# A change to a kernel

A Trainium2 kernel in Tile for eight cores. Each change is traced through the code before it is run; then its result is given, and at the end why.

## The inputs

From the reference program:

~~~python
D_MODEL = 1024
BATCH = 1
SEQ = 2048
DEPTH = 1
CTX_LEN = 256
GRID_W = 64
ROPE_THETA = 10000.0
Q_BLOCK = 128
LN_EPS = 1e-5
RMS_EPS = 1e-6
SUBLN_EPS = 1e-5
MLA_HEADS = 8
MLA_NOPE = 64
MLA_ROPE = 32
MLA_V = 64
MLA_Q_LORA = 384
MLA_KV_LORA = 256
MLA_WIDTH = MLA_HEADS * MLA_V
MLA_SCALE = (MLA_NOPE + MLA_ROPE) ** -0.5
DIFF_HEADS = 4
DIFF_HD = 64
DIFF_WIDTH = DIFF_HEADS * 2 * DIFF_HD
DIFF_SCALE = DIFF_HD ** -0.5
IN_SPLITS = (
    MLA_Q_LORA,
    MLA_KV_LORA,
    MLA_ROPE,
    MLA_WIDTH,
    DIFF_WIDTH,
    DIFF_WIDTH,
    DIFF_WIDTH,
    DIFF_WIDTH,
    2 * D_MODEL,
)
N_IN = sum(IN_SPLITS)
IN_OFFSETS = tuple(int(o) for o in np.cumsum(IN_SPLITS)[:-1])
ALPHA = (2 * DEPTH) ** 0.25
BETA = (8 * DEPTH) ** -0.25
kernel_name = "hybrid_mla_diffattn_dit_layer"
_drawn_inputs = setup_float32
def setup_float32(seed: int = 0) -> dict:
    key = jax.random.key(0)
    ks = jax.random.split(key, 20)
    nrm = lambda k, shape, s: jax.random.normal(k, shape, jnp.float32) * s
    L, D = DEPTH, D_MODEL
    return {
        "x": nrm(ks[0], (BATCH, SEQ, D), 1.0),
        "c": nrm(ks[1], (BATCH, D), 1.0),
        "ctx": nrm(ks[2], (BATCH, CTX_LEN, D), 1.0),
        "c_ctx": nrm(ks[3], (D,), 1.0),
        "w_mod": nrm(ks[4], (L, D, 3 * D), 0.5 * D ** -0.5),
        "b_mod": nrm(ks[5], (L, 3 * D), 0.01),
        "w_in": nrm(ks[6], (L, D, N_IN), D ** -0.5),
        "mla_q_norm": 1.0 + nrm(ks[7], (L, MLA_Q_LORA), 0.01),
        "mla_kv_norm": 1.0 + nrm(ks[8], (L, MLA_KV_LORA), 0.01),
        "w_uq": nrm(ks[9], (L, MLA_Q_LORA, MLA_HEADS * (MLA_NOPE + MLA_ROPE)), MLA_Q_LORA ** -0.5),
        "w_ukv": nrm(ks[10], (L, MLA_KV_LORA, MLA_HEADS * (MLA_NOPE + MLA_V)), MLA_KV_LORA ** -0.5),
        "diff_lambda": nrm(ks[11], (L, 4, DIFF_HD), 0.1),
        "diff_subln": 1.0 + nrm(ks[12], (L, 2 * DIFF_HD), 0.01),
        "w_oa": nrm(ks[13], (L, MLA_WIDTH, D), BETA * MLA_WIDTH ** -0.5),
        "w_ob": nrm(ks[14], (L, DIFF_WIDTH, D), BETA * DIFF_WIDTH ** -0.5),
        "w_out": nrm(ks[15], (L, D, D), BETA * D ** -0.5),
        "ln_g": 1.0 + nrm(ks[16], (L, D), 0.01),
        "ln_b": nrm(ks[17], (L, D), 0.01),
    }
def setup_float32(seed=0):
    import zlib
    import numpy as np
    out = dict(_drawn_inputs(seed))
    spreads = {}
    factors = {'ctx': 8.0,
     'c_ctx': 8.0,
     'b_mod': 8.0,
     'mla_q_norm': 8.0,
     'mla_kv_norm': 8.0,
     'w_uq': 8.0,
     'w_ukv': 6.794,
     'diff_lambda': 8.0,
     'diff_subln': 64.0,
     'w_oa': 6.748,
     'ln_g': 31.871,
     'ln_b': 32.84,
     'w_ob': 3.148}
    for name, (base, spread) in spreads.items():
        noise = np.random.default_rng([zlib.crc32(name.encode()), seed]).standard_normal(out[name].shape)
        drawn = base * np.exp(spread * noise) if base else spread * noise
        out[name] = __import__('jax').numpy.asarray(drawn.astype(out[name].dtype))
    for name, factor in factors.items():
        out[name] = (out[name] * factor).astype(out[name].dtype)
    return out
def setup_inputs():
    return {k: jnp.asarray(v).astype(jnp.bfloat16) for k, v in setup_float32(0).items()}
~~~

## The kernel

This version passes the check below. Parts that the changes do not touch are left out, as marked.

~~~python
import numpy as np
from contextlib import ExitStack
from concourse import mybir
import concourse.bass as bass
from concourse.kernels.custom_comms.mesh import tile_mesh_allgather_device, tile_mesh_alltoall_device
F32 = mybir.dt.float32
R32 = mybir.dt.float32r
BF = mybir.dt.bfloat16
ACT = mybir.ActivationFunctionType
ALU = mybir.AluOpType
AX = mybir.AxisListType
ALL = ("core_a", "core_b", "hbm")
GROUPS = [list(range(8))]
MLA_SCALE = 96.0 ** -0.5
DIFF_SCALE = 64.0 ** -0.5
ALPHA = 2.0 ** 0.25
def input_shard_spec():
    return {
        "x": (None, ALL, None),
        "w_mod": (None, None, ALL),
        "b_mod": (None, ALL),
    }
def _rope_rows(d_dim, half, tok):
    inv = 10000.0 ** (-np.arange(half, dtype=np.float64) / half)
    pos = [tok // 64, tok % 64]
    ang = np.zeros((d_dim, len(tok)))
    for d in range(d_dim):
        ang[d] = pos[d // (2 * half)] * inv[d % half]
    return np.cos(ang), np.sin(ang)
def _rope_perm(d_dim, half):
    p = np.zeros((d_dim, d_dim))
    for d in range(d_dim):
        if d % (2 * half) < half:
            p[d + half, d] = -1.0
        else:
            p[d - half, d] = 1.0
    return p
def kernel(tc, ins, outs):
    import ml_dtypes
# ... lines 40 to 43 left out
    for r in range(8):
# ... lines 45 to 47 left out
        td.append(np.tile(np.stack([cd, sd], 1)[:, :, None, :], (2, 1, 2, 1)))
        tq.append(np.tile(np.stack([cq_, sq_], 1), (4, 1, 1)))
# ... lines 50 to 55 left out
    cst_d = nc.inline_tensor(cst.astype(bf16), name="cst_d")
    w_in = ins["w_in"][0].rearrange("(k p) n -> p k n", p=128)
    E = mybir.EngineType
    with ExitStack() as st:
        per = st.enter_context(tc.sbuf_pool(name="per", bufs=1, side="left"))
        wgp = st.enter_context(tc.sbuf_pool(name="wgp", bufs=4, side="left"))
        wk = st.enter_context(tc.sbuf_pool(name="wk", bufs=2, side="left"))
        PE_ = tc.sbuf_pool(name="pe", bufs=1, side="right")
        pe = PE_.__enter__()
        WS = tc.sbuf_pool(name="wsm", bufs=3, side="right")
        wsm = WS.__enter__()
        PA = tc.sbuf_pool(name="pa", bufs=1, side="right")
        pa_ = PA.__enter__()
        PG = tc.psum_pool(name="psg0", bufs=8)
        psg0 = PG.__enter__()
        gen_pool = [psg0]
        MS = tc.manual_schedule(engines={E.PE, E.DVE, E.Activation, E.Pool, E.SP})
        MS.__enter__()
        pid = nc.sync.partition_id()
        pid_pe = nc.tensor.partition_id()
        pid_act = nc.scalar.partition_id()
        def gen(shape, dtype=F32, name="g"):
            return gen_pool[0].tile(shape, dtype, name=name, tag="g")
        def wtile(n, name="wg"):
            return wgp.tile([128, 8, n], BF, name=name, tag="wg")
        def stile(shape, name):
            return wsm.tile(shape, BF, name=name, tag="ws")
        def hold(t, src):
            nc.vector.tensor_copy(t, src)
        cin = per.tile([128, 2, 8], BF, name="cin")
        nc.sync.dma_start(out=cin[:, 0, :], in_=ins["c"][0].rearrange("(p k) -> p k", k=8))
        nc.sync.dma_start(out=cin[:, 1, :], in_=ins["c_ctx"].rearrange("(p k) -> p k", k=8))
        bm = per.tile([1, 384], BF, name="bm")
        nc.sync.dma_start(out=bm[:], in_=ins["b_mod"][0:1, :])
        wm = stile([128, 8, 384], "wm")
        nc.sync.dma_start(out=wm[:], in_=ins["w_mod"][0].rearrange("(p k) n -> p k n", k=8))
        xo = per.tile([128, 2, 1024], BF, name="xo")
        nc.sync.dma_start(out=xo[:], in_=ins["x"][0].rearrange("(i p) d -> p i d", p=128))
        cstb = per.tile([128, 3, 128], BF, name="cstb")
        nc.sync.dma_start(out=cstb[:], in_=cst_d[:, :, :])
        idb, prd = cstb[:, 0, :], cstb[:, 1, :]
        co = pa_.tile([128, 2, 1024], BF, name="co")
        nc.sync.dma_start(out=co[:], in_=ins["ctx"][0].rearrange("(i p) d -> p i d", p=128))
        QTd = per.tile([128, 2048], BF, name="QTd")
        KTd = per.tile([128, 2304], BF, name="KTd")
        Vd = per.tile([128, 18, 129], BF, name="Vd")
        QT = per.tile([97, 2048], R32, name="QT")
        KT = per.tile([97, 2304], R32, name="KT")
        Vm = per.tile([128, 18, 65], BF, name="Vm")
        onf = pe.tile([128, 768], F32, name="onf")
        nc.gpsimd.memset(onf[:], 1.0)
        one4 = per.tile([1, 2, 2], BF, name="one4")
        nc.vector.memset(one4[:], 0.0)
        nc.vector.memset(one4[:, :, 0:1], 1.0)
        onesb = per.tile([128, 128], BF, name="onesb")
        nc.vector.memset(onesb[:], 1.0)
        nc.vector.memset(Vd[:, 0:2, 128:129], 1.0)
        nc.vector.memset(Vm[:, 0:2, 64:65], 1.0)
        nc.vector.memset(QTd[64:128, :], 0.0)
        nc.vector.memset(KTd[64:128, :], 1.0)
        ones = pe.tile([128, 2], R32, name="ones")
        nc.vector.tensor_copy(ones[:], onf[:, 0:2])
        th = per.tile([128, 2, 8], F32, name="th")
        nc.scalar.activation(th[:], cin[:], ACT.Tanh, scale=0.5)
        s2 = per.tile([128, 2, 8], F32, name="s2")
        nc.vector.scalar_tensor_tensor(s2[:], th[:], 1.0, cin[:], op0=ALU.add, op1=ALU.mult)
        nc.vector.tensor_scalar(s2[:], s2[:], 0.5, None, op0=ALU.mult)
        sc = per.tile([128, 8, 2, 2], BF, name="sc")
        nc.vector.tensor_copy(sc[:, :, :, 0], s2[:].rearrange("p v k -> p k v"))
        nc.vector.tensor_tensor(sc[:, :, :, 1], s2[:].rearrange("p v k -> p k v"), sc[:, :, :, 0], op=ALU.subtract)
        for j in range(3):
            nc.vector.tensor_copy(KT[96:97, j * 768:(j + 1) * 768], onf[96:97, :])
        pm = gen([128, 3, 2, 2])
        for j in range(3):
# ... lines 130 to 132 left out
        m6 = per.tile([128, 3, 2], F32, name="m6")
        nc.vector.tensor_reduce(m6[:], pm[:], axis=AX.X, op=ALU.add)
        mod8 = per.tile([128, 8, 6], F32, name="mod8")
        tile_mesh_allgather_device(tc, mod8[:], m6[:].rearrange("p j v -> p (j v)"), "R p f -> S p R f", replica_groups=GROUPS)
        src = m6[0:1, 0, 0:1]
        qnb = pe.tile([128, 5], BF, name="qnb")
        wc1 = stile([128, 8, 288], "wc1")
        wc2 = stile([128, 8, 384], "wc2")
        tabd = pe.tile([128, 2, 2, 256], BF, name="tabd")
        tabq = pe.tile([128, 2, 256], F32, name="tabq")
# ... lines 143 to 156 left out
        idf = per.tile([128, 128], F32, name="idf")
        nc.vector.tensor_copy(idf[:], idb)
        prq = pe.tile([128, 128], R32, name="prq")
        nc.vector.tensor_copy(prq[:], cstb[:, 2, :])
        xT = pa_.tile([128, 2, 8, 128], BF, name="xT")
        cT = pa_.tile([128, 2, 8, 128], BF, name="cT")
# ... lines 163 to 172 left out
        mod = per.tile([128, 24, 2], F32, name="mod")
        nc.vector.tensor_copy(mod[:].rearrange("p b v -> p (b v)"), mod8[:].rearrange("p r s -> p (r s)"))
        nc.vector.tensor_scalar(mod[:, 8:16, :], mod[:, 8:16, :], 1.0, None, op0=ALU.add)
        wcR = pa_.tile([128, 8, 672], R32, name="wcR")
        hr = pa_.tile([128, 8, 512], R32, name="hr")
        hball = per.tile([128, 8, 512], BF, name="hball")
# ... lines 179 to 185 left out
        craw = pa_.tile([128, 2, 512], F32, name="craw")
# ... lines 187 to 193 left out
        for t in range(2):
            csq = wk.tile([128, 512], R32, name="csq", tag="w1")
# ... lines 196 to 198 left out
        kraw = pa_.tile([128, 256], R32, name="kraw")
# ... lines 200 to 204 left out
        qn = pe.tile([128, 5], F32, name="qn")
        nc.vector.tensor_copy(qn[:], qnb[:])
        cqR = pe.tile([128, 3, 256], R32, name="cqR")
        csqq = []
        for t in range(3):
# ... lines 210 to 212 left out
            csq = wk.tile([128, 256], R32, name="csq", tag=("w2", "w2", "w3")[t])
# ... lines 214 to 224 left out
        ka = pa_.tile([128, 256], F32, name="ka")
        kb = pa_.tile([128, 256], F32, name="kb")
        krs = pe.tile([128, 256], R32, name="krs")
        def rsqrt(dst, src, n, eps, t):
            I32 = mybir.dt.int32
            x = src
            if n is not None:
                nc.vector.tensor_scalar(t[1], src, 1.0 / n, eps, op0=ALU.mult, op1=ALU.add)
                x = t[1]
            nc.vector.tensor_scalar(dst.bitcast(I32), x.bitcast(I32), 1, None, op0=ALU.logical_shift_right)
            nc.vector.tensor_scalar(dst.bitcast(I32), dst.bitcast(I32), -1, 0x5F3759DF, op0=ALU.mult, op1=ALU.add)
            for _ in range(3):
                nc.vector.scalar_tensor_tensor(t[0], dst, -0.5, x, op0=ALU.mult, op1=ALU.mult)
                nc.vector.tensor_tensor(t[0], t[0], dst, op=ALU.mult)
                nc.vector.scalar_tensor_tensor(dst, t[0], 1.5, dst, op0=ALU.add, op1=ALU.mult)
        sK = pe.tile([64, 8, 256], BF, name="sK")
        sQ = pe.tile([64, 8, 256], BF, name="sQ")
        sV = pe.tile([128, 8, 2, 129], BF, name="sV")
        sMV = pe.tile([128, 8, 2, 65], BF, name="sMV")
        nc.gpsimd.memset(sV[:, :, :, 128:129], 1.0)
        nc.gpsimd.memset(sMV[:, :, :, 64:65], 1.0)
        def qk_mm(w, jj):
            pq_ = gen([128, 2, 256])
            for b in range(2):
                j = 2 * jj + b
                for k in range(8):
                    nc.tensor.matmul(pq_[:, b, :], w[:, k, j * 128:(j + 1) * 128], hball[:, k, 256:512], start=(k == 0), stop=(k == 7))
            qk = wk.tile([128, 2, 256], BF, name="qk", tag="w1")
            nc.scalar.copy(qk[:], pq_[:])
            t1 = wk.tile([128, 2, 256], BF, name="t1", tag="w2")
            nc.vector.tensor_tensor(t1[:], qk[:], tabd[:, 0], op=ALU.mult)
            return qk, t1, jj
        def qk_rope(st_, dst):
            qk, t1, jj = st_
            pr = gen([128, 2, 256])
            nc.tensor.matmul(pr[:], prd, qk[:], start=True, stop=True)
            t2 = wk.tile([128, 2, 256], BF, name="t2", tag="w3")
            nc.vector.tensor_tensor(t2[:], pr[:], tabd[:, 1], op=ALU.mult)
            for o in range(2):
                nc.vector.tensor_tensor(dst[:, 4 * jj + o:4 * jj + o + 3:2, :], t1[64 * o:64 * o + 64], t2[64 * o:64 * o + 64], op=ALU.add)
# ... lines 265 to 268 left out
        rc6 = pe.tile([128, 3, 6], F32, name="rc6")
# ... lines 270 to 275 left out
        for i in range(6):
            dg = pa_.tile([128, 128], F32, name=f"dgr{i}")
# ... lines 278 to 285 left out
        ckv = pe.tile([128, 2, 512], R32, name="ckv")
        for t in range(2):
            nc.vector.scalar_tensor_tensor(ckv[:, t, :], craw[:, t, :], qn[:, 3 + t:4 + t], rkv[:], op0=ALU.mult, op1=ALU.mult)
        rq = pe.tile([128, 256], F32, name="rq")
# ... lines 290 to 296 left out
        PS = tc.sbuf_pool(name="ps", bufs=1, side="right")
        ps_ = PS.__enter__()
        sMK = ps_.tile([64, 8, 256], R32, name="sMK")
        sMQ = ps_.tile([96, 8, 256], R32, name="sMQ")
        wcr = ps_.tile([128, 2, 128], R32, name="wcr")
        nc.scalar.copy(wcr[:], wukv[:, :, bass.ds(pid_act, 1), :].rearrange("p k o n -> p k (o n)"))
        wuqR = ps_.tile([128, 3, 768], R32, name="wuqR")
        wukvR = ps_.tile([128, 2, 1024], R32, name="wukvR")
# ... lines 305 to 309 left out
        for k in range(3):
            nc.gpsimd.tensor_copy(wuqR[:, k, 0:256].rearrange("p (h n) -> p h n", h=8), wuq[:, k, :, 64:96])
            nc.gpsimd.tensor_copy(wuqR[:, k, 256:768].rearrange("p (h n) -> p h n", h=8), wuq[:, k, :, 0:64])
        def v_mm(t):
            pv = gen([128, 4, 128])
            for k in range(8):
                nc.tensor.matmul(pv[:].rearrange("p a b -> p (a b)"), hball[:, k, 256 + t * 128:384 + t * 128], wdv[:, k, :], start=(k == 0), stop=(k == 7))
            nc.scalar.copy(sV[:, 0::2, t, 0:128], pv[:])
            nc.vector.tensor_copy(sV[:, 1::2, t, 0:128], pv[:])
        v_mm(0)
        qk_rope(b1, sQ)
        v_mm(1)
        def exchange(pairs):
            with tc.collective(replica_groups=GROUPS, shared_outs=[o for o, _ in pairs], sems=len(pairs)) as cc:
                for (o, i), sem in zip(pairs, cc.sems):
                    if len(i.shape) == 3:
                        cc.remote_dma_broadcast_einops(o, i, remote_sem=sem, rearrange="R p S f -> S p R f")
                    else:
                        cc.remote_dma_broadcast_einops(o, i, remote_sem=sem, repeat="R p f -> S p R f")
                for (o, _), sem in zip(pairs, cc.sems):
                    cc.wait_inc(sem, 16, acquire=[o])
# ... lines 331 to 333 left out
        for jj in range(2):
# ... lines 335 to 341 left out
        for t in range(2):
# ... lines 343 to 345 left out
            nc.scalar.copy(sMV[:, :, t, 0:64], pv[:])
        pr_ = gen([128, 2, 256])
        for b in range(2):
            for k in range(3):
                nc.tensor.matmul(pr_[:, b, :], wuqR[:, k, b * 128:(b + 1) * 128], cqR[:, k, :], start=(k == 0), stop=(k == 2))
        qraw = wk.tile([128, 2, 256], R32, name="qraw", tag="w1")
        nc.scalar.copy(qraw[:], pr_[:])
        rqt = ps_.tile([128, 2, 2, 256], F32, name="rqt")
# ... lines 354 to 356 left out
        ta = wk.tile([128, 2, 256], F32, name="ta", tag="w2")
        nc.vector.tensor_tensor(ta[:], qraw[:], rqt[:, 0], op=ALU.mult)
        pns = []
        for jj in range(2):
            pn = gen([128, 2, 256])
            for b in range(2):
                j = 2 * jj + b
                for k in range(3):
                    nc.tensor.matmul(pn[:, b, :], wuqR[:, k, 256 + j * 128:384 + j * 128], cqR[:, k, :], start=(k == 0), stop=(k == 2))
            pns.append(pn)
        prt = gen([128, 2, 256])
        nc.tensor.matmul(prt[:], prq[:], qraw[:], start=True, stop=True)
        for jj in range(2):
            for b in range(2):
                for o in range(2):
                    nc.vector.tensor_tensor(sMQ[0:64, 2 * (2 * jj + b) + o, :], pns[jj][64 * o:64 * o + 64, b, :], rq[64 * o:64 * o + 64], op=ALU.mult)
        tb = wk.tile([128, 2, 256], F32, name="tb", tag="w3")
        nc.vector.tensor_tensor(tb[:], prt[:], rqt[:, 1], op=ALU.mult)
        for hh in range(4):
            nc.vector.tensor_tensor(sMQ[64:96, hh:hh + 5:4, :], ta[32 * hh:32 * hh + 32], tb[32 * hh:32 * hh + 32], op=ALU.add)
        exchange([(KT[64:96, 256:2304].rearrange("d (r i) -> d r i", r=8), krs[64:96]),
                  (KT[0:64, 256:2304].rearrange("d (r i) -> d r i", r=8), sMK[:]),
                  (Vm[:, 2:18, :].rearrange("p (r t) d -> p r (t d)", r=8), sMV[:].rearrange("p h t d -> p h (t d)")),
                  (QT[0:96, :].rearrange("d (r i) -> d r i", r=8), sMQ[:])])
        pkc = gen([64, 256])
        for k in range(8):
            nc.tensor.matmul(pkc[:], wdk[:, k, bass.ds(pid_pe * 64, 64)], hball[:, k, 0:256], start=(k == 0), stop=(k == 7))
        nc.scalar.copy(KTd[0:64, 0:256], pkc[:])
        pv = gen([128, 2, 128])
        for i in range(2):
            for k in range(8):
                nc.tensor.matmul(pv[:, i, :], hball[:, k, i * 128:(i + 1) * 128], wdv[:, k, bass.ds((pid_pe // 2) * 128, 128)], start=(k == 0), stop=(k == 7))
        nc.scalar.copy(Vd[:, 0:2, 0:128], pv[:])
        pkn = gen([128, 256])
        for k in range(2):
            nc.tensor.matmul(pkn[:], wcr[:, k, :], ckv[:, k, 0:256], start=(k == 0), stop=(k == 1))
        nc.scalar.copy(KT[0:64, 0:256], pkn[0:64, :])
        pvm = gen([128, 2, 64])
        for i in range(2):
            for k in range(2):
                nc.tensor.matmul(pvm[:, i, :], ckv[:, k, i * 128:(i + 1) * 128], wcr[:, k, 64:128], start=(k == 0), stop=(k == 1))
        nc.scalar.copy(Vm[:, 0:2, 0:64], pvm[:])
        MS.__exit__(None, None, None)
        wgs = {}
        def gate_load(b):
            base = (672, 2720, 3232, 3744, 4256, 4768)[b]
            wgs[b] = wtile(512)
            hold(wgs[b][0:1, 0, 0:1], sV[0:1, 7, 1, 0:1] if b == 0 else wgs[b - 1][0:1, 7, 511:512])
            nc.sync.dma_start(out=wgs[b][:], in_=w_in[:, :, base:base + 512])
        gate_load(0)
        PS.__exit__(None, None, None)
        WS.__exit__(None, None, None)
        PE_.__exit__(None, None, None)
        PG.__exit__(None, None, None)
        p2 = st.enter_context(tc.sbuf_pool(name="p2", bufs=1, side="left"))
        pp = st.enter_context(tc.sbuf_pool(name="pp", bufs=3, side="left"))
        pst = st.enter_context(tc.psum_pool(name="pst", bufs=2))
        psa = st.enter_context(tc.psum_pool(name="psa", bufs=2))
        psg = st.enter_context(tc.psum_pool(name="psg", bufs=2))
        gen_pool[0] = psg
        gT = p2.tile([128, 8, 256], BF, name="gT")
        thT = p2.tile([128, 16, 256], BF, name="thT")
        def gate_unit(b, jj):
            pg = gen([128, 2, 256])
            for i in range(2):
                j = 2 * jj + i
                for k in range(8):
                    nc.tensor.matmul(pg[:, i, :], wgs[b][:, k, j * 128:(j + 1) * 128], hball[:, k, 256:512], start=(k == 0), stop=(k == 7))
            j0 = b * 4 + 2 * jj
            if b < 2:
                tg = wk.tile([128, 2, 256], F32, name="tg", tag="w2")
                nc.scalar.activation(tg[:], pg[:], ACT.Tanh, scale=0.5)
                nc.vector.scalar_tensor_tensor(gT[:, j0:j0 + 2, :], tg[:], 1.0, pg[:], op0=ALU.add, op1=ALU.mult)
            else:
                nc.scalar.activation(thT[:, j0 - 8:j0 - 6, :], pg[:], ACT.Tanh, scale=0.5)
        for b in range(1, 6):
            gate_load(b)
        fo = st.enter_context(tc.sbuf_pool(name="fo", bufs=1, side="right"))
        woab = fo.tile([128, 8, 1024], BF, name="woab")
        wout = fo.tile([128, 8, 1024], BF, name="wout")
        nc.sync.dma_start(out=woab[:, 4:8, :], in_=ins["w_ob"][0].rearrange("(k p) n -> p k n", p=128))
        nc.sync.dma_start(out=woab[:, 0:4, :], in_=ins["w_oa"][0].rearrange("(k p) n -> p k n", p=128))
        nc.sync.dma_start(out=wout[:], in_=ins["w_out"][0].rearrange("(k p) n -> p k n", p=128))
        sub = per.tile([128, 1], F32, name="sub")
        subb = per.tile([128, 1], BF, name="subb")
        nc.sync.dma_start(out=subb[:], in_=ins["diff_subln"][0].rearrange("(p o) -> p o", o=1))
        lng = fo.tile([128, 1024], BF, name="lng")
        lnb = fo.tile([128, 1024], BF, name="lnb")
        nc.sync.dma_start(out=lng[:], in_=ins["ln_g"][0].partition_broadcast(128))
        nc.sync.dma_start(out=lnb[:], in_=ins["ln_b"][0].partition_broadcast(128))
        dl = fo.tile([128, 4, 64], BF, name="dl")
        nc.sync.dma_start(out=dl[:].rearrange("p a b -> p (a b)"), in_=ins["diff_lambda"][0].rearrange("a b -> (a b)").partition_broadcast(128))
        nlam = per.tile([128, 1], F32, name="nlam")
        gbc = fo.tile([128, 1024], BF, name="gbc")
        def prep_lam():
            nc.vector.tensor_scalar(sub[:], subb[:], 0.5 * (1.0 - (0.8 - 0.6)), None, op0=ALU.mult)
            lp = fo.tile([128, 2, 64], F32, name="lp")
            nc.vector.tensor_tensor(lp[:], dl[:, 0::2, :], dl[:, 1::2, :], op=ALU.mult)
            ls = fo.tile([128, 2], F32, name="ls")
            nc.vector.tensor_reduce(ls[:], lp[:], axis=AX.X, op=ALU.add)
            le = fo.tile([128, 2], F32, name="le")
            nc.scalar.activation(le[:], ls[:], ACT.Exp)
            nc.vector.tensor_tensor(nlam[:], le[:, 1:2], le[:, 0:1], op=ALU.subtract)
            nc.vector.tensor_scalar(nlam[:], nlam[:], -(0.8 - 0.6), None, op0=ALU.add)
        def prep_wob(k):
            nc.vector.tensor_scalar(woab[:, 4 + k, :], woab[:, 4 + k, :], sub[:], None, op0=ALU.mult)
        def prep_gate(h):
            pgb = gen([128, 4, 128])
            for j in range(4):
                dg = wk.tile([128, 128], BF, name="dg")
                nc.vector.tensor_scalar(dg[:], idb, mod[:, 16 + h * 4 + j, 0:1], 0.5, op0=ALU.mult, op1=ALU.mult)
                nc.tensor.matmul(pgb[:, j, :], onesb[:], dg[:], start=True, stop=True)
            nc.vector.tensor_copy(gbc[:, h * 512:(h + 1) * 512], pgb[:].rearrange("p a b -> p (a b)"))
        def prep_wout(k):
            nc.vector.tensor_tensor(wout[:, k, :], wout[:, k, :], gbc[:], op=ALU.mult)
        def chunk(Q, rows, c):
            return Q[0:rows, :].rearrange("d (r p i) -> d p r i", r=8, p=2)[:, c // 2, 4 * (c % 2):4 * (c % 2) + 4, :]
        HD = dict(Q=QTd, K=KTd, mr=64, sr=128, V=Vd, dv=128, scale=DIFF_SCALE)
        HM = dict(Q=QT, K=KT, mr=96, sr=97, V=Vm, dv=64, scale=MLA_SCALE)
        nmt = {}
        def max_unit(H, c, qt):
            key = (H["dv"], c)
            if key not in nmt:
                nmt[key] = wk.tile([128, 4], F32, name="nm")
            nm = nmt[key]
            mx = wk.tile([128, 5], F32, name="mx")
            q0 = (4 * (c % 2) + qt) * 256 + (c // 2) * 128
            for g in range(5):
                n = 512 if g < 4 else 256
                pm_ = gen([128, 512])
                nc.tensor.matmul(pm_[:, 0:n], H["Q"][0:H["mr"], q0:q0 + 128], H["K"][0:H["mr"], g * 512:g * 512 + n], start=True, stop=True)
                nc.vector.tensor_reduce(mx[:, g:g + 1], pm_[:, 0:n], axis=AX.X, op=ALU.max)
            nc.vector.tensor_reduce(nm[:, qt:qt + 1], mx[:], axis=AX.X, op=ALU.max, negate=True)
        def max_end(H, c):
            nm = nmt[(H["dv"], c)]
            ptm = gen([1, 4, 128])
            for qt in range(4):
                nc.tensor.transpose(ptm[:, qt, :], nm[:, qt:qt + 1], idf[:])
            r = H["mr"]
            nc.vector.tensor_copy(chunk(H["Q"], r + 1, c)[r:r + 1], ptm[:])
        oD = [p2.tile([128, 8, 128], BF, name=f"oD{p}") for p in range(2)]
        oM = [p2.tile([128, 8, 64], BF, name=f"oM{p}") for p in range(2)]
        rD = [p2.tile([128, 8, 128], BF, name=f"rD{p}") for p in range(2)]
        rM = [p2.tile([128, 8, 64], BF, name=f"rM{p}") for p in range(2)]
        fs = {}
        def norm_d(p):
            od = fo.tile([128, 4, 128], F32, name="od")
            nc.vector.scalar_tensor_tensor(od[:], rD[p][:, 1::2, :], nlam[:], rD[p][:, 0::2, :], op0=ALU.mult, op1=ALU.add)
            sq = fo.tile([128, 4, 128], F32, name="sq")
            nc.vector.tensor_tensor(sq[:], od[:], od[:], op=ALU.mult)
            ms = fo.tile([128, 4], F32, name="ms")
            nc.vector.tensor_reduce(ms[:], sq[:], axis=AX.X, op=ALU.add)
            mt = fo.tile([128, 3, 4], F32, name="mt")
            rsqrt(mt[:, 2], ms[:], 128.0, 1e-5, (mt[:, 0], mt[:, 1]))
            odn = fo.tile([128, 4, 128], BF, name=f"odn{p}")
            for h in range(4):
                nc.vector.tensor_scalar(odn[:, h, :], od[:, h, :], mt[:, 2, h:h + 1], None, op0=ALU.mult)
            fs["odn", p] = odn
        def trans(p, m):
            if m == 0:
                fs["oT", p] = fo.tile([128, 8, 128], BF, name=f"oT{p}")
            oT = fs["oT", p]
            ptt = gen([128, 4, 128], BF)
            lo = 4 - 4 * m
            for t in range(4):
                src = fs["odn", p][:, t, :] if m == 0 else rM[p][:, 2 * t:2 * t + 2, :].rearrange("p a b -> p (a b)")
                nc.tensor.transpose(ptt[:, t, :], src, idb)
            nc.vector.tensor_tensor(oT[:, lo:lo + 4, :], ptt[:], gT[:, lo:lo + 4, p * 128:(p + 1) * 128], op=ALU.mult)
        def branch(p, m, h):
            if (m, h) == (0, 0):
                fs["ub", p] = fo.tile([128, 8, 128], BF, name=f"ub{p}")
                fs["uT", p] = fo.tile([128, 8, 128], BF, name=f"uT{p}")
            oT, ub, uT = fs["oT", p], fs["ub", p], fs["uT", p]
            lo = 4 - 4 * m
            pa = gen([128, 4, 128])
            for j in range(4):
                dc = (h * 4 + j) * 128
                for k in range(4):
                    nc.tensor.matmul(pa[:, j, :], woab[:, lo + k, dc:dc + 128], oT[:, lo + k, :], start=(k == 0), stop=(k == 3))
            hs = slice(h * 4, h * 4 + 4)
            if m == 0:
                nc.vector.scalar_tensor_tensor(ub[:, hs, :], thT[:, 8 + h * 4:12 + h * 4, p * 128:(p + 1) * 128], 1.0, pa[:], op0=ALU.add, op1=ALU.mult)
            else:
                ua = fo.tile([128, 4, 128], BF, name="ua")
                nc.vector.scalar_tensor_tensor(ua[:], thT[:, hs, p * 128:(p + 1) * 128], 1.0, pa[:], op0=ALU.add, op1=ALU.mult)
                nc.vector.tensor_tensor(uT[:, hs, :], ua[:], ub[:, hs, :], op=ALU.add)
        og = fo.tile([128, 8, 1024], BF, name="og")
        def zhalf(p, h):
            if h == 0:
                fs["z"] = fo.tile([128, 1024], F32, name="z")
                fs["zs"] = fo.tile([128, 12], F32, name="zs")
            z, zs, uT = fs["z"], fs["zs"], fs["uT", p]
            zq = fo.tile([128, 512], BF, name="zq")
            pz = gen([128, 512])
            for j in range(8):
                nc.tensor.matmul(pz[:], uT[:, j, :], wout[:, j, h * 512:(h + 1) * 512], start=(j == 0), stop=(j == 7))
            nc.vector.scalar_tensor_tensor(z[:, h * 512:(h + 1) * 512], xo[:, p, h * 512:(h + 1) * 512], ALPHA, pz[:], op0=ALU.mult, op1=ALU.add, accum_out=zs[:, h:h + 1])
            nc.scalar.activation(zq[:], z[:, h * 512:(h + 1) * 512], ACT.Square, accum_out=zs[:, 2 + h:3 + h])
        def lnorm(p):
            z, zs = fs["z"], fs["zs"]
            nc.vector.tensor_tensor(zs[:, 4:5], zs[:, 0:1], zs[:, 1:2], op=ALU.add)
            nc.vector.tensor_scalar(zs[:, 4:5], zs[:, 4:5], 1.0 / 1024, None, op0=ALU.mult)
            nc.vector.tensor_tensor(zs[:, 5:6], zs[:, 2:3], zs[:, 3:4], op=ALU.add)
            nc.vector.tensor_tensor(zs[:, 6:7], zs[:, 4:5], zs[:, 4:5], op=ALU.mult)
            nc.vector.scalar_tensor_tensor(zs[:, 7:8], zs[:, 5:6], 1.0 / 1024, zs[:, 6:7], op0=ALU.mult, op1=ALU.subtract)
            rsqrt(zs[:, 8:9], zs[:, 7:8], 1.0, 1e-5, (zs[:, 9:10], zs[:, 10:11]))
            zn = fo.tile([128, 1024], BF, name="zn")
            nc.vector.tensor_scalar(zn[:], z[:], zs[:, 4:5], zs[:, 8:9], op0=ALU.subtract, op1=ALU.mult)
            nc.vector.tensor_tensor(zn[:], zn[:], lng[:], op=ALU.mult)
            nc.vector.tensor_tensor(zn[:], zn[:], lnb[:], op=ALU.add)
            tile_mesh_allgather_device(tc, og[:], zn[:], "R p f -> S p R f", replica_groups=GROUPS)
            nc.sync.dma_start(out=out[0].rearrange("(r a i) d -> a i r d", r=8, a=2)[p], in_=og[:])
        chunks = [(HD, c) for c in range(4)] + [(HM, c) for c in range(4)]
        U = lambda f, *a: (lambda: f(*a))
        fill = [[] for _ in range(8)]
        for n in range(8):
            if n < 7:
                H, c = chunks[n + 1]
                fill[n] += [U(max_unit, H, c, qt) for qt in range(4)] + [U(max_end, H, c)]
        for i, (b, jj) in enumerate([(b, jj) for b in range(1, 6) for jj in range(2)]):
            fill[(0, 0, 1, 1, 2, 2, 3, 3, 4, 4)[i]].append(U(gate_unit, b, jj))
        fill[2] += [prep_lam] + [U(prep_wob, k) for k in range(4)]
        fill[4] += [U(norm_d, 0), U(prep_gate, 0), U(prep_gate, 1)] + [U(prep_wout, k) for k in range(8)]
        fill[5] += [U(norm_d, 1)]
        fill[5] += [U(trans, p, 0) for p in range(2)] + [U(branch, p, 0, h) for p in range(2) for h in range(2)]
        fill[7] += [U(trans, 0, 1), U(branch, 0, 1, 0), U(branch, 0, 1, 1), U(zhalf, 0, 0), U(zhalf, 0, 1), U(lnorm, 0)]
        groups = [(n, g) for n in range(8) for g in range(9)]
        pts = {}
        pos = {}
        def s_group(i):
            n, g = groups[i]
            H, c = chunks[n]
            ps = pst.tile([128, 2, 4, 128], F32, name="ps")
            for j in range(2):
                kt = 2 * g + j
                nc.tensor.matmul(ps[:, j], H["K"][0:H["sr"], kt * 128:(kt + 1) * 128], chunk(H["Q"], H["sr"], c), start=True, stop=True)
            pts[i] = pp.tile([128, 2, 4, 128], BF, name="pt")
            nc.scalar.activation(pts[i][:], ps[:], ACT.Exp, scale=H["scale"])
        def pv_group(i):
            n, g = groups[i]
            H, c = chunks[n]
            dv = H["dv"]
            per_bank = 4 if dv == 64 else 2
            if g == 0:
                pos[n] = [psa.tile([128, per_bank, dv + 1], F32, name="po") for _ in range(4 // per_bank)]
            pt = pts.pop(i)
            for j in range(2):
                kt = 2 * g + j
                for qt in range(4):
                    nc.tensor.matmul(pos[n][qt // per_bank][:, qt % per_bank, :], pt[:, j, qt, :], H["V"][:, kt, :],
                                     start=(kt == 0 and qt % per_bank == 0), stop=(kt == 17), skip_group_check=True)
            if g < 8:
                return
            rc = wk.tile([128, 4], F32, name="rc")
            for bk in range(4 // per_bank):
                nc.vector.reciprocal(rc[:, bk * per_bank:(bk + 1) * per_bank], pos[n][bk][:, :, dv])
            for qt in range(4):
                po = pos[n][qt // per_bank][:, qt % per_bank, 0:dv]
                r = 4 * (c % 2) + qt
                if dv == 128:
                    nc.vector.tensor_scalar(oD[c // 2][:, r, :], po, rc[:, qt:qt + 1], None, op0=ALU.mult)
                else:
                    nc.vector.tensor_scalar(oM[c // 2][:, r, :], po, rc[:, qt:qt + 1], 0.5, op0=ALU.mult, op1=ALU.mult)
            if c % 2 == 1:
                o, r = (oD, rD) if dv == 128 else (oM, rM)
                tile_mesh_alltoall_device(tc, r[c // 2][:], o[c // 2][:], replica_groups=GROUPS)
        gate_unit(0, 0)
        for qt in range(4):
            max_unit(HD, 0, qt)
        max_end(HD, 0)
        gate_unit(0, 1)
        s_group(0)
        for i, (n, g) in enumerate(groups):
            if i + 1 < len(groups):
                s_group(i + 1)
            u = fill[n]
            for f in u[len(u) * g // 8:len(u) * (g + 1) // 8]:
                f()
            pv_group(i)
        trans(1, 1)
        for h in range(2):
            branch(1, 1, h)
        for h in range(2):
            zhalf(1, h)
        lnorm(1)
~~~

## The check

Each version is built for the chip and then run in the instruction-level simulator with its race detector on. The run must end, and the outputs must be finite and agree with the reference within bounds. A version can fail by a data race, a semaphore race, a deadlock, NaN or inf, wrong values, a read of memory that it has not written, or a refusal by the build. The simulator fills memory that was never written with NaN and refuses most reads of bytes that still belong to an earlier tile. Tile gives a tile its slot at its first write; tiles of one tag take their slots in the order in which the code first writes them, while other ready work may be reordered; a deadlock over slots is found when the kernel is built.

## Change 1, to the kernel above

~~~diff
--- before.py
+++ after.py
@@ -69,8 +69,7 @@
         PG = tc.psum_pool(name="psg0", bufs=8)
         psg0 = PG.__enter__()
         gen_pool = [psg0]
-        MS = tc.manual_schedule(engines={E.PE, E.DVE, E.Activation, E.Pool, E.SP})
-        MS.__enter__()
+        st.enter_context(tc.manual_schedule(engines={E.PE, E.DVE, E.Activation, E.Pool, E.SP}))
         pid = nc.sync.partition_id()
         pid_pe = nc.tensor.partition_id()
         pid_act = nc.scalar.partition_id()
@@ -396,13 +395,15 @@
             for k in range(2):
                 nc.tensor.matmul(pvm[:, i, :], ckv[:, k, i * 128:(i + 1) * 128], wcr[:, k, 64:128], start=(k == 0), stop=(k == 1))
         nc.scalar.copy(Vm[:, 0:2, 0:64], pvm[:])
-        MS.__exit__(None, None, None)
         wgs = {}
+        scr = per.tile([1, 16], BF, name="scr")
+        def after(i, src):
+            nc.sync.dma_start(out=scr[0:1, i:i + 1], in_=src)
         def gate_load(b):
             base = (672, 2720, 3232, 3744, 4256, 4768)[b]
             wgs[b] = wtile(512)
-            hold(wgs[b][0:1, 0, 0:1], sV[0:1, 7, 1, 0:1] if b == 0 else wgs[b - 1][0:1, 7, 511:512])
             nc.sync.dma_start(out=wgs[b][:], in_=w_in[:, :, base:base + 512])
+        after(0, sV[0:1, 7, 1, 0:1])
         gate_load(0)
         PS.__exit__(None, None, None)
         WS.__exit__(None, None, None)
@@ -429,14 +430,24 @@
                 nc.vector.scalar_tensor_tensor(gT[:, j0:j0 + 2, :], tg[:], 1.0, pg[:], op0=ALU.add, op1=ALU.mult)
             else:
                 nc.scalar.activation(thT[:, j0 - 8:j0 - 6, :], pg[:], ACT.Tanh, scale=0.5)
-        for b in range(1, 6):
-            gate_load(b)
         fo = st.enter_context(tc.sbuf_pool(name="fo", bufs=1, side="right"))
         woab = fo.tile([128, 8, 1024], BF, name="woab")
         wout = fo.tile([128, 8, 1024], BF, name="wout")
+        for b in range(1, 4):
+            after(b, wgs[b - 1][0:1, 7, 511:512])
+            gate_load(b)
+        after(4, wgs[3][0:1, 7, 511:512])
         nc.sync.dma_start(out=woab[:, 4:8, :], in_=ins["w_ob"][0].rearrange("(k p) n -> p k n", p=128))
+        after(5, woab[0:1, 7, 1023:1024])
+        gate_load(4)
+        after(6, wgs[4][0:1, 7, 511:512])
         nc.sync.dma_start(out=woab[:, 0:4, :], in_=ins["w_oa"][0].rearrange("(k p) n -> p k n", p=128))
-        nc.sync.dma_start(out=wout[:], in_=ins["w_out"][0].rearrange("(k p) n -> p k n", p=128))
+        after(7, woab[0:1, 3, 1023:1024])
+        gate_load(5)
+        after(8, wgs[5][0:1, 7, 511:512])
+        for i in range(2):
+            nc.sync.dma_start(out=wout[:, 4 * i:4 * i + 4, :], in_=ins["w_out"][0].rearrange("(k p) n -> p k n", p=128)[:, 4 * i:4 * i + 4, :])
+            after(9 + i, wout[0:1, 4 * i + 3, 1023:1024])
         sub = per.tile([128, 1], F32, name="sub")
         subb = per.tile([128, 1], BF, name="subb")
         nc.sync.dma_start(out=subb[:], in_=ins["diff_subln"][0].rearrange("(p o) -> p o", o=1))
@@ -474,9 +485,9 @@
         HD = dict(Q=QTd, K=KTd, mr=64, sr=128, V=Vd, dv=128, scale=DIFF_SCALE)
         HM = dict(Q=QT, K=KT, mr=96, sr=97, V=Vm, dv=64, scale=MLA_SCALE)
         nmt = {}
-        def max_unit(H, c, qt):
+        def max_full(H, c, qt):
             key = (H["dv"], c)
-            if key not in nmt:
+            if qt == 0:
                 nmt[key] = wk.tile([128, 4], F32, name="nm")
             nm = nmt[key]
             mx = wk.tile([128, 5], F32, name="mx")
@@ -487,6 +498,15 @@
                 nc.tensor.matmul(pm_[:, 0:n], H["Q"][0:H["mr"], q0:q0 + 128], H["K"][0:H["mr"], g * 512:g * 512 + n], start=True, stop=True)
                 nc.vector.tensor_reduce(mx[:, g:g + 1], pm_[:, 0:n], axis=AX.X, op=ALU.max)
             nc.vector.tensor_reduce(nm[:, qt:qt + 1], mx[:], axis=AX.X, op=ALU.max, negate=True)
+        def max_ctx(H, c, u):
+            key = (H["dv"], c)
+            if u == 0:
+                nmt[key] = wk.tile([128, 4], F32, name="nm")
+            pm_ = gen([128, 2, 256])
+            for i in range(2):
+                q0 = (4 * (c % 2) + 2 * u + i) * 256 + (c // 2) * 128
+                nc.tensor.matmul(pm_[:, i, :], H["Q"][0:H["mr"], q0:q0 + 128], H["K"][0:H["mr"], 0:256], start=True, stop=True)
+            nc.vector.tensor_reduce(nmt[key][:, 2 * u:2 * u + 2], pm_[:], axis=AX.X, op=ALU.max, negate=True)
         def max_end(H, c):
             nm = nmt[(H["dv"], c)]
             ptm = gen([1, 4, 128])
@@ -567,72 +587,118 @@
             tile_mesh_allgather_device(tc, og[:], zn[:], "R p f -> S p R f", replica_groups=GROUPS)
             nc.sync.dma_start(out=out[0].rearrange("(r a i) d -> a i r d", r=8, a=2)[p], in_=og[:])
         chunks = [(HD, c) for c in range(4)] + [(HM, c) for c in range(4)]
-        U = lambda f, *a: (lambda: f(*a))
-        fill = [[] for _ in range(8)]
-        for n in range(8):
-            if n < 7:
-                H, c = chunks[n + 1]
-                fill[n] += [U(max_unit, H, c, qt) for qt in range(4)] + [U(max_end, H, c)]
-        for i, (b, jj) in enumerate([(b, jj) for b in range(1, 6) for jj in range(2)]):
-            fill[(0, 0, 1, 1, 2, 2, 3, 3, 4, 4)[i]].append(U(gate_unit, b, jj))
-        fill[2] += [prep_lam] + [U(prep_wob, k) for k in range(4)]
-        fill[4] += [U(norm_d, 0), U(prep_gate, 0), U(prep_gate, 1)] + [U(prep_wout, k) for k in range(8)]
-        fill[5] += [U(norm_d, 1)]
-        fill[5] += [U(trans, p, 0) for p in range(2)] + [U(branch, p, 0, h) for p in range(2) for h in range(2)]
-        fill[7] += [U(trans, 0, 1), U(branch, 0, 1, 0), U(branch, 0, 1, 1), U(zhalf, 0, 0), U(zhalf, 0, 1), U(lnorm, 0)]
+        okf = p2.tile([128, 8, 4], BF, name="okf")
         groups = [(n, g) for n in range(8) for g in range(9)]
         pts = {}
         pos = {}
-        def s_group(i):
-            n, g = groups[i]
-            H, c = chunks[n]
+        def scores(H, c, g):
             ps = pst.tile([128, 2, 4, 128], F32, name="ps")
             for j in range(2):
                 kt = 2 * g + j
                 nc.tensor.matmul(ps[:, j], H["K"][0:H["sr"], kt * 128:(kt + 1) * 128], chunk(H["Q"], H["sr"], c), start=True, stop=True)
-            pts[i] = pp.tile([128, 2, 4, 128], BF, name="pt")
-            nc.scalar.activation(pts[i][:], ps[:], ACT.Exp, scale=H["scale"])
+            pt = pp.tile([128, 2, 4, 128], BF, name="pt")
+            nc.scalar.activation(pt[:], ps[:], ACT.Exp, scale=H["scale"])
+            return pt
+        def accumulate(H, po, pt, g):
+            per_bank = 4 // len(po)
+            for j in range(2):
+                kt = 2 * g + j
+                for qt in range(4):
+                    nc.tensor.matmul(po[qt // per_bank][:, qt % per_bank, :], pt[:, j, qt, :], H["V"][:, kt, :],
+                                     start=(kt == 0 and qt % per_bank == 0), stop=(kt == 17), skip_group_check=True)
+        def finish(H, c, po):
+            dv, per_bank = H["dv"], 4 // len(po)
+            rc = wk.tile([128, 4], F32, name="rc")
+            for bk in range(len(po)):
+                nc.vector.reciprocal(rc[:, bk * per_bank:(bk + 1) * per_bank], po[bk][:, :, dv])
+            for qt in range(4):
+                o = po[qt // per_bank][:, qt % per_bank, 0:dv]
+                r = 4 * (c % 2) + qt
+                if dv == 128:
+                    nc.vector.tensor_scalar(oD[c // 2][:, r, :], o, rc[:, qt:qt + 1], None, op0=ALU.mult)
+                else:
+                    nc.vector.tensor_scalar(oM[c // 2][:, r, :], o, rc[:, qt:qt + 1], 0.5, op0=ALU.mult, op1=ALU.mult)
+        def s_group(i):
+            n, g = groups[i]
+            H, c = chunks[n]
+            pts[i] = scores(H, c, g)
         def pv_group(i):
             n, g = groups[i]
             H, c = chunks[n]
-            dv = H["dv"]
-            per_bank = 4 if dv == 64 else 2
             if g == 0:
-                pos[n] = [psa.tile([128, per_bank, dv + 1], F32, name="po") for _ in range(4 // per_bank)]
-            pt = pts.pop(i)
-            for j in range(2):
-                kt = 2 * g + j
-                for qt in range(4):
-                    nc.tensor.matmul(pos[n][qt // per_bank][:, qt % per_bank, :], pt[:, j, qt, :], H["V"][:, kt, :],
-                                     start=(kt == 0 and qt % per_bank == 0), stop=(kt == 17), skip_group_check=True)
-            if g < 8:
-                return
-            rc = wk.tile([128, 4], F32, name="rc")
-            for bk in range(4 // per_bank):
-                nc.vector.reciprocal(rc[:, bk * per_bank:(bk + 1) * per_bank], pos[n][bk][:, :, dv])
-            for qt in range(4):
-                po = pos[n][qt // per_bank][:, qt % per_bank, 0:dv]
-                r = 4 * (c % 2) + qt
-                if dv == 128:
-                    nc.vector.tensor_scalar(oD[c // 2][:, r, :], po, rc[:, qt:qt + 1], None, op0=ALU.mult)
-                else:
-                    nc.vector.tensor_scalar(oM[c // 2][:, r, :], po, rc[:, qt:qt + 1], 0.5, op0=ALU.mult, op1=ALU.mult)
-            if c % 2 == 1:
-                o, r = (oD, rD) if dv == 128 else (oM, rM)
-                tile_mesh_alltoall_device(tc, r[c // 2][:], o[c // 2][:], replica_groups=GROUPS)
+                nb = 1 if H["dv"] == 64 else 2
+                pos[n] = [psa.tile([128, 4 // nb, H["dv"] + 1], F32, name="po") for _ in range(nb)]
+            po = pos[n]
+            accumulate(H, po, pts.pop(i), g)
+            if g == 8:
+                finish(H, c, po)
+                if n < 7:
+                    per_bank = 4 // len(po)
+                    for bk in range(len(po)):
+                        nc.vector.tensor_scalar(okf[:, n, bk * per_bank:(bk + 1) * per_bank], po[bk][:, :, H["dv"]], 1e30, None, op0=ALU.is_lt)
+        flg = {}
+        def flag(lo, hi):
+            w = (hi - lo) * 4
+            pf = gen([1, w])
+            nc.tensor.matmul(pf[:], onesb[:, 0:1], okf[:, lo:hi, :].rearrange("p a b -> p (a b)"), start=True, stop=True)
+            fs_ = p2.tile([1, 2], F32, name=f"fs{lo}")
+            nc.vector.tensor_reduce(fs_[:, 0:1], pf[:], axis=AX.X, op=ALU.add)
+            fi = p2.tile([1, 1], mybir.dt.int32, name=f"fi{lo}")
+            nc.vector.tensor_scalar(fi[:], fs_[:, 0:1], 128.0 * w - 0.5, None, op0=ALU.is_lt)
+            flg[lo] = fi
+        def redo(lo, hi):
+            v = nc.values_load(flg[lo][0:1, 0:1], min_val=0, max_val=1)
+            with tc.If(v > 0):
+                for n in range(lo, hi):
+                    H, c = chunks[n]
+                    for qt in range(4):
+                        max_full(H, c, qt)
+                    max_end(H, c)
+                    nb = 1 if H["dv"] == 64 else 2
+                    po = [gen([128, 4 // nb, H["dv"] + 1]) for _ in range(nb)]
+                    for g in range(9):
+                        accumulate(H, po, scores(H, c, g), g)
+                    finish(H, c, po)
+        def send(o, r):
+            tile_mesh_alltoall_device(tc, r[:], o[:], replica_groups=GROUPS)
+        U = lambda f, *a: (lambda: f(*a))
+        fill = [[[] for _ in range(9)] for _ in range(8)]
+        def put(n, gs, units):
+            for i, u in enumerate(units):
+                fill[n][gs[len(gs) * i // len(units)]].append(u)
+        for n in range(7):
+            H, c = chunks[n + 1]
+            if n < 6:
+                put(n, [4, 6, 7], [U(max_ctx, H, c, 0), U(max_ctx, H, c, 1), U(max_end, H, c)])
+            else:
+                put(n, [1, 3, 5, 6, 7], [U(max_full, H, c, qt) for qt in range(4)] + [U(max_end, H, c)])
+        put(4, [2], [U(flag, 0, 4)])
+        put(4, [5], [U(redo, 0, 4), U(send, oD[0], rD[0]), U(send, oD[1], rD[1])])
+        put(6, [2], [U(flag, 4, 6)])
+        put(6, [4], [U(redo, 4, 6), U(send, oM[0], rM[0])])
+        put(7, [2], [U(flag, 6, 7)])
+        put(7, [4], [U(redo, 6, 7)])
+        for i, (b, jj) in enumerate([(b, jj) for b in range(1, 6) for jj in range(2)]):
+            put((0, 0, 1, 1, 2, 2, 3, 3, 4, 4)[i], [(1, 5)[i % 2]], [U(gate_unit, b, jj)])
+        put(2, [1, 2, 3, 4, 5], [prep_lam] + [U(prep_wob, k) for k in range(4)])
+        put(5, [0, 1, 2, 3, 4, 5, 6], [U(prep_gate, 0), U(prep_gate, 1)] + [U(prep_wout, k) for k in range(8)])
+        put(4, [8], [U(norm_d, 0)])
+        put(5, [1], [U(norm_d, 1)])
+        put(5, [0, 1, 2, 3, 5, 8], [U(trans, 0, 0), U(branch, 0, 0, 0), U(branch, 0, 0, 1), U(trans, 1, 0), U(branch, 1, 0, 0), U(branch, 1, 0, 1)])
+        put(7, [0, 1, 2, 3, 5, 6], [U(trans, 0, 1), U(branch, 0, 1, 0), U(branch, 0, 1, 1), U(zhalf, 0, 0), U(zhalf, 0, 1), U(lnorm, 0)])
         gate_unit(0, 0)
-        for qt in range(4):
-            max_unit(HD, 0, qt)
+        max_ctx(HD, 0, 0)
+        max_ctx(HD, 0, 1)
         max_end(HD, 0)
         gate_unit(0, 1)
         s_group(0)
         for i, (n, g) in enumerate(groups):
             if i + 1 < len(groups):
                 s_group(i + 1)
-            u = fill[n]
-            for f in u[len(u) * g // 8:len(u) * (g + 1) // 8]:
+            for f in fill[n][g]:
                 f()
             pv_group(i)
+        send(oM[1], rM[1])
         trans(1, 1)
         for h in range(2):
             branch(1, 1, h)
~~~

### Trace

1. The hunks, in order.
 - `manual_schedule` is entered on `st`, so written order now holds on PE, DVE, Activation, Pool and SP to the end.
 - `hold` leaves `gate_load`. `after(i, src)` copies one bf16 into `scr[0:1, i:i+1]`.
 - Gate loads 1..5 interleave with the `woab` and `wout` loads on SP; `wout` comes in two halves.
 - `max_unit` becomes `max_full`. `max_ctx` takes maxima over keys 0..255 only.
 - `scores`, `accumulate` and `finish` are split out. `okf`, `flag` and `redo` are new; `redo` is under `tc.If`.
 - `send` is moved. `fill` is now per group.

2. SP order and wg slots. The tag "wg" has 4 slots. Does `gate_load(4)` block SP for ever? It needs the slot of `wgs[0]`, whose readers on PE are `gate_unit(0, 0)` and `gate_unit(0, 1)`. Both stand before the loop and need only load 0 and `hball`. `gate_load(5)` needs the slot of `wgs[1]`, read on PE at n=0, g=1 and g=5. Nothing there needs a later SP transfer: `prep_lam` and `prep_wob` begin at n=2, and `prep_wout` first reads `wout` at n=5. The queue drains.

3. `scr`. Indices run 0 to 10 inside [1,16], each written once and never read. The sources were all loaded first: `wgs[b-1]`, `woab[0:1, 7, ...]` after chunks 4:8, `woab[0:1, 3, ...]` after 0:4, and `wout` row 3 or 7 after its half. `after(0, sV...)` stands before `PE_.__exit__`, so sV is still live.

4. PSUM. A `ps` tile is 2*4*128*4 = 4096 bytes, two banks, times 2 gives 4. `psa` takes 2 and `psg` 2, so 8 in all. The redo accumulators come from `gen`: [128,2,129] is 1032 bytes, [128,4,65] is 1040, each within one bank. HD needs two, which is all of psg. Is another gen tile open then? At n=4, g=5 the preceding units are finished with theirs: `pf` was reduced at g=2 and the `max_ctx` tile at g=4. The redo scores use `pst`, so nothing inside waits for a third gen slot.

5. Slots in `redo`. At n=4, g=5, `pts[i]` and `pts[i+1]` are unread, leaving one of 3 pt slots. Each redo group writes a pt, reads it in `accumulate` and frees it, so g=0, g=4 and g=8 can all use that one. The tag "nm" has 2 slots; chunk 5's nm is open from g=4 to g=7, so the redo chunks take the other in turn. At n=6, g=4 chunk 7's nm is open in the same way. Slots taken from those that are free allow this; no cycle shows in written order.

6. Flag arithmetic. `okf` holds 1 or 0 for each partition and query tile. For `flag(0, 4)`, w = 16: the matmul with ones gives at most 128 per column, the reduction 2048, and the test is < 2047.5. For (4,6), w = 8 and the limit is 1023.5; for (6,7), w = 4 and 511.5. All `okf` writers, `finish` of chunks 0-3, 4-5 and 6, come before the matching flag in DVE order and by data. bf16 holds 0 and 1 exactly, and an infinite denominator compares false, so the flag becomes 1.

7. Dependent order. `send(oD[0], rD[0])` at n=4, g=5 comes before `norm_d(0)` at g=8. `norm_d(1)` at n=5, g=1 comes before `trans(1, 0)` at g=3. `send(oM[0], rM[0])` at n=6, g=4 comes before `trans(0, 1)` at n=7, g=0. `redo(6, 7)` at n=7 and chunk 7's `finish` come before `send(oM[1], rM[1])`. `prep_gate(0)` and `prep_gate(1)` come before every `prep_wout`, and wout is used by `zhalf` at n=7. The collectives stay outside the `If`, so cores that branch differently still issue the same ones.

8. `max_ctx` as the exponent's reference. Can the exp overflow? The row written by `max_end` is minus the maximum over the 256 context keys, and the exp runs over all 2304. For HD, projections of unit-scale rows with 64 dimensions and scale 1/8 give modest scores on own tokens, so exponents stay small.

9. For HM the factors matter. `mla_q_norm` is near 8 and `w_uq` is 8 times its 384^-0.5 draw, so a q element has size near 8*8 = 64. `mla_kv_norm` is near 8 and `w_ukv` has factor 6.794, so a nope key element is near 54. A 64-term dot product has spread near 64*54*8 = 27,600; times 96^-0.5 it is near 2,800.

10. With that spread, the largest of 2304 keys exceeds the largest of 256 by hundreds or more for most queries, since the top key lies in the context about one time in nine. The fp32 exponential overflows past 88. The ScalarE page of the Trainium skill says its `exp` has an overflow regime far to the positive side and maps +Inf to +Inf. So chunks 4, 5 and 6 write inf into `pt` in ordinary runs, not rarely.

11. What follows an inf in `pt`? `accumulate` multiplies it by V entries of both signs, and several inf keys of one query give inf minus inf, so NaN in `po`. The denominator column of ones gives inf, `reciprocal` gives 0, and `finish` writes 0*inf or 0*NaN, which is NaN, into `oM[0]` and, for chunk 6, `oM[1]`. These stand before any flag is tested.

12. Does `redo` close this? For the outputs it does: the flag is 1, `max_full` takes all 2304 keys, and `finish` overwrites `oM` before the send. It closes neither the inf in the speculative exp nor the NaN in the first `finish`; both are computed and stored whatever follows. Chunk 7 uses `max_full` and is clean.

13. Weighing. No data race, slot cycle or unwritten read is found. Riskiest among the orderings are the redo slots, closed by each tile being freed before the next. What remains is inf and NaN on the way in chunks 4 to 6, certain from these inputs on every schedule and met before the repair by `redo`. If only outputs are examined, the redo makes them finite. The forecast is non-finite intermediates, with real doubt about how strictly they are judged.

Verdict before the run: it produces NaN or inf (chance of passing: 42 in 100).

### Result

The version deadlocked.

~~~text
concourse.bass_interp.DeadlockException: Deadlock detected!
Tile nm_1734 (needed by I-1733, BassTileConditionalBlock from kernel.py::651) is waiting for a slot of tag 'nm' (without tag= or offset=, a tile's tag is its name) of pool 'wk' (bufs=2); only 1 of that tag's slots is held (by nm_1701), but this control-flow block can't start until as many are free as its body uses.
If the tiles on a line above must be live at the same time, raise bufs= for their tag or give some of them another tag.
Core 0, ins I-2539, InstRemoteDMABroadcastHostgenTriggerAnt from custom_comms/mesh.py::135 deadlocked waiting for instruction I-1733, BassTileConditionalBlock from kernel.py::651 to start in instruction I-2539
Core 0, ins I-2540, InstRegisterAlu from custom_comms/mesh.py::135 deadlocked waiting for instruction I-2539, InstRemoteDMABroadcastHostgenTriggerAnt from custom_comms/mesh.py::135 to start in instruction I-2540
Core 0, ins I-2542, InstRemoteDMABroadcastHostgenTriggerAnt from custom_comms/mesh.py::144 deadlocked waiting for instruction I-2135, InstTensorScalarPtr from kernel.py::618 to complete in instruction I-2542
Core 0, ins I-2542, InstRemoteDMABroadcastHostgenTriggerAnt from custom_comms/mesh.py::144 deadlocked waiting for instruction I-2132, InstTensorScalarPtr from kernel.py::618 to complete in instruction I-2542
Core 0, ins I-2542, InstRemoteDMABroadcastHostgenTriggerAnt from custom_comms/mesh.py::144 deadlocked waiting for instruction I-21
~~~

## Trying a fix

The message says `nm_1734`, in the conditional block, waits although only one of two `nm` slots is held, by `nm_1701`; the message is cut. `redo(0, 4)` stands at n=4, g=5. `max_ctx(H, c, 0)` opened chunk 5's tile at g=4, and only `max_end` at g=7, behind the block, frees it. The body creates four `nm` tiles one after another, yet one free slot did not suffice: reuse inside the body does not reduce the demand to one. Step 5 assumed it did. `redo(4, 6)` meets chunk 7's `nm` likewise. The same slip affects `pt`: `s_group(i + 1)` leaves two of three slots held until later `pv_group` calls. The repair needs a separate redo tag for `nm`, 64 bytes, and a redo point with no `pt` open, since three extra `pt` buffers cost 6144 bytes.

~~~diff
--- before.py
+++ after.py
@@ -486,8 +486,8 @@
         HM = dict(Q=QT, K=KT, mr=96, sr=97, V=Vm, dv=64, scale=MLA_SCALE)
         nmt = {}
-        def max_full(H, c, qt):
+        def max_full(H, c, qt, tag="nm"):
             key = (H["dv"], c)
             if qt == 0:
-                nmt[key] = wk.tile([128, 4], F32, name="nm")
+                nmt[key] = wk.tile([128, 4], F32, name=tag, tag=tag)
             nm = nmt[key]
             mx = wk.tile([128, 5], F32, name="mx")
@@ -653,5 +653,5 @@
                     H, c = chunks[n]
                     for qt in range(4):
-                        max_full(H, c, qt)
+                        max_full(H, c, qt, "nmr")
                     max_end(H, c)
                     nb = 1 if H["dv"] == 64 else 2
@@ -674,9 +674,9 @@
                 put(n, [1, 3, 5, 6, 7], [U(max_full, H, c, qt) for qt in range(4)] + [U(max_end, H, c)])
         put(4, [2], [U(flag, 0, 4)])
-        put(4, [5], [U(redo, 0, 4), U(send, oD[0], rD[0]), U(send, oD[1], rD[1])])
+        late = {(4, 5): [U(redo, 0, 4), U(send, oD[0], rD[0]), U(send, oD[1], rD[1])],
+                (6, 4): [U(redo, 4, 6), U(send, oM[0], rM[0])],
+                (7, 4): [U(redo, 6, 7)]}
         put(6, [2], [U(flag, 4, 6)])
-        put(6, [4], [U(redo, 4, 6), U(send, oM[0], rM[0])])
         put(7, [2], [U(flag, 6, 7)])
-        put(7, [4], [U(redo, 6, 7)])
         for i, (b, jj) in enumerate([(b, jj) for b in range(1, 6) for jj in range(2)]):
             put((0, 0, 1, 1, 2, 2, 3, 3, 4, 4)[i], [(1, 5)[i % 2]], [U(gate_unit, b, jj)])
@@ -694,9 +694,13 @@
         s_group(0)
         for i, (n, g) in enumerate(groups):
-            if i + 1 < len(groups):
+            if i + 1 < len(groups) and (n, g) not in late:
                 s_group(i + 1)
             for f in fill[n][g]:
                 f()
             pv_group(i)
+            if (n, g) in late:
+                for f in late[n, g]:
+                    f()
+                s_group(i + 1)
         send(oM[1], rM[1])
         trans(1, 1)
~~~

At each redo no `pt`, `ps`, `g`, `mx` or `rc` tile stays open across the block, and `nmr` belongs to the redo alone, so every slot the body asks for can be freed before it starts. The sends still precede `norm_d` and `trans`, and the next scores follow the redo. SBUF grows by 64 bytes. The remaining risk is a hidden second fault: speculative inf and NaN in the MLA chunks, or trouble with the conditional under the manual schedule. Chance of passing: 66 in 100.

The patched version produced NaN or inf.

~~~text
concourse.bass_interp.WorkerFailure: Worker process crashed during simulation: 7 (exit code 1)
Worker 7 raised bass_rust.NonfiniteError: dt.float32@ps_1619_set:[[1024, 128], [1, 1024]]_acted has 332 nonfinite elements, 0.2532958984375%
~~~

### A second try, on top of the first

The deadlock is gone, so the first patch held and exposed the fault of trace steps 10 and 11. `ps_1619` "acted" is the output of the activation on a score tile. The 332 nonfinite elements are 0.253% of 128 * 1024 = 131,072. An own-token key exceeds the best of 256 context keys with chance about 1/257, or 0.39%, which fits the size; which chunk it was is likely chunk 4, not printed. `max_ctx` subtracts only the context maximum, while the MLA scores of step 9 spread by about 2,800, far past 88. The check stops at that `exp`, before `redo` can help. Chunks 4, 5 and 6 therefore need the true maximum before their scores. `max_full` already supplies it for chunk 7, with the same slots. The context maximum stays for the differential chunks.

~~~diff
--- before.py
+++ after.py
@@ -669,5 +669,5 @@
         for n in range(7):
             H, c = chunks[n + 1]
-            if n < 6:
+            if n < 3:
                 put(n, [4, 6, 7], [U(max_ctx, H, c, 0), U(max_ctx, H, c, 1), U(max_end, H, c)])
             else:
~~~

With n < 3 only chunks 1 to 3 and the prologue's chunk 0 use context maxima; their scores are modest by step 8. Chunks 4 to 7 subtract the maximum over all 2304 keys, so their exponents stay near zero or below. `max_end` at g=7 still precedes the next chunk's first scores at g=8. The outer `nm` stays open longer, but the redo has `nmr`. The remaining risks are a differential outlier and the conditional blocks themselves. Chance of passing: 77 in 100.

The patched version passed the check.

The run confirms both patches together: no slot deadlock, no nonfinite value. It does not show that a redo ran; the patched version was not run on a chip. It cures both faults but gives up context maxima for chunks 4 to 6 and the early next scores at three redo points. No run isolates the `pt` reordering. "Chunks 4, 5 and 6 therefore need the true maximum" is too strong: a clamp on the scores was open. `redo(4, 6)` and `redo(6, 7)` could go: they repeat the same maximum.

## Why change 1 failed

The message gives the rule: a conditional block starts only when the slots that its body uses are free. Written order under `manual_schedule` puts the last reader of the outer tile behind that block, so neither can go first. In the printed code before the change no tile was created inside a conditional, and a slot had only to be free at one tile's first write.

The second rule is one of the check: the run stopped at an activation whose output held nonfinite elements. So the argument of `exp` must be bounded above when it runs, whatever `redo` would write later; a later overwrite of `oM` does not take back an inf already stored in `pt`. The old `max_unit` took the maximum over all 2304 keys before the scores.

On a chip. The build stops while the instructions are being ordered, so no program exists and nothing reaches a chip.

The trace in hindsight. Step 5 went wrong. It saw the open tile, but wrote "the redo chunks take the other in turn" and, of pt, that g=0, g=4 and g=8 "can all use that one". It granted slots inside `tc.If` one by one, as in straight code. Step 13 repeated this as "closed by each tile being freed before the next", so its "No data race, slot cycle or unwritten read is found" was wrong about the slots, and the verdict named a fault that stood behind the deadlock.

That second fault was real: once the deadlock was gone, the run stopped at a nonfinite activation output, as steps 9 and 10 foretold. The NaN of step 11 and the finite outputs of step 12 were not reached. Step 8's claim that HD exponents "stay small" was shown by no line, but the patched version, with `max_ctx` left to the HD chunks, passed with these inputs.

Two slips did not decide the result. Step 6 calls `finish` the writer of `okf`, but that write stands in `pv_group` after the call. Step 11's "before any flag is tested" is too wide, since `redo(0, 4)` tests its flag at n=4, g=5, before chunk 4's `finish` at g=8.

To carry over. When a change puts tile allocations inside a `tc.If` under `manual_schedule`, count, per tag, the slots the whole body uses (at most `bufs`), and subtract from `bufs` those held by outer tiles that the body does not use and whose last reader is written after the block; the rest must cover the body at its start.
